# A change to a kernel

A Trainium2 kernel in raw Bass. Each change is traced through the code before it is run; then its result is given, and at the end why.

## The inputs

From the reference program:

~~~python
D_MODEL = 1024
BATCH = 1
SEQ = 256
DEPTH = 2
F32 = jnp.float32
EPS = 1e-6
MEM_LEN = 256
MAX_POS_OFFSET = 1024
SSM_WIDTH = 512
SSM_GROUP = 16
SSM_GROUPS = SSM_WIDTH // SSM_GROUP
SSM_STATE = 64
DT_MIN = 1e-3
DT_MAX = 1e-1
ATT_HEAD_DIM = 64
ATT_SLOTS = 4
DIL_PAIRS = ((128, 1), (512, 4), (2048, 16))
N_DIL = len(DIL_PAIRS)
ATT_HEADS = ATT_SLOTS * N_DIL
ATT_WIDTH = ATT_HEADS * ATT_HEAD_DIM
ATT_OUT = ATT_SLOTS * ATT_HEAD_DIM
BLOCK = 128
ROPE_THETA = 10000.0
X_HEADS = 4
X_HEAD_DIM = 128
X_WIDTH = X_HEADS * X_HEAD_DIM
N_BRANCH = 3
IN_COLS = SSM_WIDTH + 3 * ATT_WIDTH + X_WIDTH + N_BRANCH * D_MODEL
D_FF = 2816
N_EXPERTS = 8
TOP_K = 2
D_FF_EXPERT = 3584
N_DENSE = (DEPTH + 1) // 2
N_MOE = DEPTH // 2
kernel_name = 'hybrid_s5_dilated_memory_moe_block'
~~~

The reference program's inputs, by name, type and shape:

~~~text
x: float32 [1, 256, 1024]
mem: float32 [1, 256, 1024]
positions: int32 [1, 256]
norm_mix: float32 [2, 1024]
w_in: float32 [2, 1024, 6400]
ssm_a_re: float32 [2, 32, 64]
ssm_a_im: float32 [2, 32, 64]
ssm_log_dt: float32 [2, 32]
ssm_b_re: float32 [2, 32, 64, 16]
ssm_b_im: float32 [2, 32, 64, 16]
ssm_c_re: float32 [2, 32, 16, 64]
ssm_c_im: float32 [2, 32, 16, 64]
ssm_d: float32 [2, 512]
ssm_w_glu: float32 [2, 512, 1024]
w_ssm_out: float32 [2, 512, 1024]
att_q_norm: float32 [2, 64]
att_k_norm: float32 [2, 64]
w_att_out: float32 [2, 256, 1024]
norm_mem: float32 [2, 1024]
w_mem_kv: float32 [2, 1024, 1024]
mem_q_norm: float32 [2, 128]
mem_k_norm: float32 [2, 128]
w_mem_out: float32 [2, 512, 1024]
w_o: float32 [2, 1024, 1024]
norm_ffn: float32 [2, 1024]
ffn_w_gate: float32 [1, 1024, 2816]
ffn_w_up: float32 [1, 1024, 2816]
ffn_w_down: float32 [1, 2816, 1024]
moe_w_router: float32 [1, 1024, 8]
moe_w_gate: float32 [1, 8, 1024, 3584]
moe_w_up: float32 [1, 8, 1024, 3584]
moe_w_down: float32 [1, 8, 3584, 1024]
~~~

## The kernel

This version passes the check below. Parts that the changes do not touch are left out, as marked.

~~~python
import math
from contextlib import ExitStack
import numpy as np
import concourse.bass as bass
from concourse import mybir
F32 = mybir.dt.float32
F32R = mybir.dt.float32r
I32 = mybir.dt.int32
ALU = mybir.AluOpType
ACT = mybir.ActivationFunctionType
AX = mybir.AxisListType
P = 128
BANK = 512
# ... lines 14 to 21 left out
def decoder_trunk(nc, x_in, mem_in, positions, norm_mix, w_in, a_re, a_im, log_dt, b_re, b_im,
# ... lines 23 to 25 left out
    _, SEQ, D = x_in.shape
    MEM = mem_in.shape[1]
    L = norm_mix.shape[0]
    C = SEQ // P
    KD = D // P
# ... lines 31 to 41 left out
    SPAN = 128
# ... lines 43 to 50 left out
    NE = router.shape[2]
# ... lines 52 to 54 left out
    KT = TILE // BANK
# ... lines 56 to 58 left out
    KV_TILES, IN_FULL = 4, COLS // BANK
    MIX_TILES = KV_TILES + 2 * IN_FULL + 1 + 2 + 2 + 1 + 2 + 4
    NF = FF // 256
    FFN_TILES = 3 * NF
# ... lines 63 to 68 left out
    def sem(name):
        if name not in sems:
            sems[name] = ctx.enter_context(nc.semaphore(name))
        return sems[name]
    def buffers(stack):
        return lambda name, shape, dt=F32: stack.enter_context(nc.sbuf_tensor(name, shape, dt))
    with ctx:
        sb = buffers(ctx)
        ps = ctx.enter_context(nc.psum_tensor("ps", [P, 8, BANK], F32))
# ... lines 78 to 83 left out
        h_hi = renamed("h_hi", [P, C, D], F32R)
# ... lines 85 to 90 left out
        with ExitStack() as idle_ring:
            aT_last = buffers(idle_ring)("aT_last", [P, 2, BANK], F32R)
            h_lo = buffers(idle_ring)("h_lo", [P, C, D], F32R)
            xe = buffers(idle_ring)("xe", [P, KD, 2 * P])
# ... lines 95 to 97 left out
        ones = sb("ones", [P, P])
        before = sb("before", [P, P])
        ramp_i = sb("ramp_i", [P, SEQ], I32)
        ramp = sb("ramp", [P, SEQ])
# ... lines 102 to 104 left out
        gains = par[:, 0:3 * L * KD].rearrange("p (i l k) -> p i l k", i=3, l=L)
        dsk = par[:, 3 * L * KD:3 * L * KD + L * KS].rearrange("p (l q) -> p l q", l=L)
        gmq = par[:, NPAR - 2 * L:NPAR].rearrange("p (g l) -> p l g", g=2)
        ss = sb("ss", [P, 4])
        rs = sb("rs", [P, 4])
# ... lines 110 to 182 left out
        ffn = ExitStack()
        fb = buffers(ffn)
        hi = fb("hi", [P, H, TILE], F32R)
        lo = fb("lo", [P, H, TILE], F32R)
        aT_hi = fb("aT_hi", [P, BANK], F32R)
        aT_lo = fb("aT_lo", [P, BANK], F32R)
        gate_act = fb("gate_act", [P, BANK])
        act_out = fb("act_out", [P, BANK])
        dense_only = ExitStack()
# ... lines 192 to 198 stand in the diff
        y_lo = fb("y_lo", [P, D], F32R)
        disp_plain = renamed("disp_plain", [P, C, 2, P], F32)
        disp = fb("disp", [P, C, 2, P], F32R)
        dispT = fb("dispT", [P, C * P], F32R)
# ... lines 203 to 209 stand in the diff
        most = fb("most", [P, 1], I32)
        ffn.close()
        TURNS = MOE_TILES // RM
        def expert_tile(p):
            return ring_e[:, p % RM, :] if p % RM < RM - 1 else hT[:].rearrange("p k t -> p (k t)")
# ... lines 215 to 217 left out
        def spread(a, axis, n):
            a = a.unsqueeze(axis)
            shape = list(a.shape)
            shape[axis] = n
            return a.to_broadcast(shape)
# ... lines 223 to 278 left out
        COL_TILES = 2 + IN_FULL + 1 + 2 + 1 + 3 * 2 + 2
# ... lines 280 to 303 left out
            return sem(name), count + l * {"columns_done": COL_TILES}.get(name, MIDDLE)
# ... lines 305 to 323 left out
        def batches_to(l, name):
            n = KD // 2 + l * sum(b for _, b in BATCHES)
            for key, b in BATCHES:
                n += 0 if l > 0 and key in ("ssm", "b", "b2", "c") else b
                if key == name:
                    return n
# ... lines 330 to 360 left out
                        sp.wait_ge(sem(name), count + (0 if n < BASE[1] + R else {"columns_done": COL_TILES}.get(name, MIDDLE)))
# ... lines 362 to 439 left out
            sp.wait_ge(sem("routed"), 1)
# ... lines 441 to 449 left out
        def _(pool):
            built = sem("pool_chain")
            n = [0]
            def chain(ins):
                n[0] += 1
                ins.then_inc(built, 1)
                pool.wait_ge(built, n[0])
# ... lines 457 to 524 left out
            for c in range(C):
                chain(nc.gpsimd.memset(gmask(c, 0), 0.0))
                chain(nc.gpsimd.affine_select(out=gmask(c, 0), in_=gmask(c, 0), compare_op=ALU.is_ge, fill=NEG,
                                              base=SPAN - c * P, pattern=[[1, (c + 1) * P]], channel_multiplier=-1))
            pool.wait_ge(sem("grid_ready"), 1)
            for c in range(C):
                for g in range(NG):
                    last = nc.gpsimd.affine_select(out=gmask(c, g), in_=gmask(c, g), compare_op=ALU.is_ge, fill=NEG,
                                                   base=c * P, pattern=[[-1, (c + 1) * P]], channel_multiplier=1)
# ... lines 534 to 544 left out
            rsqrt_mean(rs[:, 0:C], ss[:, 0:C], D, (sem("mem_squared"), 1), sem("mem_rs"))
            for l in range(L):
                if l == 0:
                    second_input(0)
                rsqrt_mean(rs[:, 2:2 + C], ss[:, 2:2 + C], D, (sem("x_squared"), 2 * l + 1), sem("x_rs"))
# ... lines 550 to 552 left out
                for v in range(NV):
                    if l == 0 and v == 1:
                        pool.wait_ge(sem("rope_ready"), 1)
                        pool.wait_ge(params, 16 * 2 * L)
# ... lines 557 to 560 left out
                    if v == 3 and l == 0:
                        pool.wait_ge(sem("qk_squared"), 1)
                        chain(nc.gpsimd.tensor_scalar(flat(rqk), flat(rqk), 1.0 / HD, EPS, ALU.mult, ALU.add))
                        for heads, done in ((slice(0, HEADS), "q_rs"), (slice(HEADS, 2 * HEADS), "qk_rs")):
                            nc.gpsimd.tensor_tensor(rqk2[:, :, heads], rqk[:, :, heads],
                                                    half_neg[:, 0:C * HEADS].rearrange("p (c h) -> p c h", c=C),
                                                    ALU.pow).then_inc(sem(done), 1)
# ... lines 568 to 570 left out
                        continue
                    w = wv[v % 2]
                    pool.wait_ge(sem("states_turned"), NV * l + v + 1)
                    nc.gpsimd.tensor_tensor(w[:, :, 0, :], wc[:, :, 0, :], wp[:, :, 1, :], ALU.subtract)
                    nc.gpsimd.tensor_tensor(w[:, :, 1, :], wc[:, :, 1, :], wp[:, :, 0, :], ALU.add).then_inc(
# ... lines 576 to 581 stand in the diff
                    ssm_zeros(1)
                    second_input(1)
                    second_output(1)
                    rotary_gains(1)
        @block.tensor
        def _(pe):
# ... lines 588 to 615 left out
            def part(n, i, tiles, lhs, k_tile, width=BANK, between=None):
                pair = 2 * (acc[0] % 2)
                if acc[0] >= 2 and i == 0:
                    pe.wait_ge(sem("columns_used"), acc[0] - 1)
                w_hi, w_lo = split_weights(n + i, width, 1)
                for c in range(C):
# ... lines 622 to 628 left out
                                             first, end)
                    if c == 0 and between is not None:
                        between()
                if i < tiles - 1:
                    last.then_inc(sem("middle_tiles_used"), 1)
# ... lines 634 to 640 stand in the diff
                w_hi, w_lo = split_weights(n + 2 * i + half)
                for c in range(C):
                    for k in range(KT):
# ... lines 644 to 649 stand in the diff
            def block_pairs(src, k0, k1, wait):
                for k in range(k0, k1, 2):
                    batch([src[:, c, (k + i) * P:(k + i + 1) * P] for i in range(2) for c in range(C)], wait)
            def mixer(l):
# ... lines 654 to 672 left out
                block_pairs(x, 0, KD, (sem("x_loaded"), 16) if l == 0 else (sem("x_ready"), 1))
# ... lines 674 to 678 left out
                pe.wait_ge(sem("transposed_used"), batches_to(l, "h"))
# ... lines 680 to 693 left out
                    pe.wait_ge(sem("columns_used"), acc[0])
# ... lines 695 to 712 left out
                def rotated_input(v):
# ... lines 714 to 719 left out
                    for r in range(2):
                        col = SEQ + r * HALF
                        for late in range(2):
                            for s, j in enumerate(visit_groups(v)):
                                o = 32 * s
                                u = step_of(uT[o:o + 32, j // 4, :], "p (k m) -> p m k")
                                if late:
                                    last = nc.tensor.matmul(ps[:, 4 + s, col + 1:col + HALF], bT2[o:o + 32, j // 4, r, :],
                                                            u[:, 1, 0:HALF - 1], start=False, stop=True,
                                                            skip_group_check=True)
# ... lines 730 to 733 left out
                def direct_output(v):
                    if v < NV - 1:
                        pe.wait_ge(sem("bu_used"), NV * l + v + 2)
                    nc.tensor.matmul(step_of(ps[:, 6 + v % 2, 0:SEQ], "p (k m) -> p m k")[:, 1, :], mT[:, v, :],
                                     step_of(uT[:, v, :], "p (k m) -> p m k")[:, 1, :], start=True, stop=False,
                                     skip_group_check=True)
# ... lines 740 to 779 left out
                    head_blocks(z, MQ0, XH, (sem("columns_used"), all_columns))
# ... lines 781 to 827 left out
                        pe.wait_ge(sem("columns_used"), acc[0] - 1)
# ... lines 829 to 838 left out
                        last.then_inc(sem("columns_done"), 1)
# ... lines 840 to 862 left out
                            pe.wait_ge(sem("columns_used"), acc[0] - 1)
# ... lines 864 to 870 left out
                            last.then_inc(sem("columns_done"), 1)
                            narrow = narrow_rows(0)
                        elif t == "out":
                            pe.wait_ge(sem("columns_used"), COL_TILES * l + SOUT_COL)
# ... lines 875 to 885 left out
                pe.wait_ge(sem("transposed_used"), batches_to(l, "att_out"))
                w_hi, w_lo = split_weights(n + 2, D)
                for half in range(2):
                    pair = 2 * (acc[0] % 2)
                    pe.wait_ge(sem("columns_used"), acc[0] - 1)
# ... lines 891 to 897 left out
                    last.then_inc(sem("columns_done"), 1)
                pe.wait_ge(sem("transposed_used"), batches_to(l, "mem_out"))
                part(n + 3, 0, 1, omT, KS)
                part(n + 4, 0, 1, omT, KS, between=lambda: block_pairs(merged, 0, KT, (sem("merged_ready"), 2 * l + 1)))
                n += 5
                pe.wait_ge(sem("transposed_used"), batches_to(l, "mem_out") + 2)
                out_half_part(n, 0, 0)
                block_pairs(merged, KT, KD, (sem("merged_ready"), 2 * l + 2))
# ... lines 906 to 912 stand in the diff
                return (hi[:, m % H, :].rearrange("p (k n) -> p k n", n=width),
                        lo[:, m % H, :].rearrange("p (k n) -> p k n", n=width))
            def dense():
                def hidden(m, half, shift=0, between=None, bank=0):
# ... lines 917 to 952 left out
                hidden(0, 0, between=lambda: block_pairs(x, KT, KD, (sem("x_mixed"), 1)))
# ... lines 954 to 983 left out
                step(NF - 1, 3 * (NF - 2), NF)
                down(NF, FFN_TILES - 1, 0, False, True, lhs=(end_hi, end_lo))
            def experts():
                def keep_busy(count):
# ... lines 988 to 1017 stand in the diff
                            for c in range(C):
                                last = nc.tensor.matmul(o, part_[:, c, k * P:(k + 1) * P],
                                                        disp[:, c].rearrange("p i s -> p (i s)"),
                                                        start=i == 0 and c == 0, stop=i == 1 and c == C - 1,
                                                        skip_group_check=True)
                    last.then_inc(sem("gathered"), 1)
                def hidden(bank, m, shift, expert_=None):
                    for i in range(2):
                        if expert_ is not None:
                            pe.wait_ge(sem("xe_ready"), 2 * expert_ + 1 + i)
# ... lines 1028 to 1061 left out
                def expert(pair, odd, last_one):
# ... lines 1063 to 1072 left out
                    def step(f, shift, first, between=None, gathers=None):
# ... lines 1074 to 1076 left out
                        if gathers == 1:
                            pe.wait_ge(sem("xe_scaled"), 2 * pair + 3)
# ... lines 1079 to 1092 left out
                    for c, half in ADD_BY_HALVES if last_one else ADD_BY_ROWS:
                        if (c, half) == (0, 0) and last_one:
                            pe.wait_ge(sem("y_half_ready"), e // NE + 1)
                        elif c == 0 and half == (1 if last_one else 0):
                            pe.wait_ge(sem("y_ready"), e + 1)
                        t = slice(c * P, (c + 1) * P)
                        o = ps[:, ADD_BANKS[2 * c + half], :]
                        d = slice(half * BANK, (half + 1) * BANK)
                        nc.tensor.matmul(o, dispT[:, t], y_hi[:, d], start=True, stop=False)
                        nc.tensor.matmul(o, dispT[:, t], y_lo[:, d], start=False, stop=True).then_inc(
# ... lines 1103 to 1121 stand in the diff
                    else:
                        gather(pair0, 0)
                        gather(pair0, 1, 4)
                    gate_first(2 * pair0)
                    if pair0 == 0:
                        for p in range(NE // 2 - 1):
                            expert(p, 0, False)
                            expert(p, 1, False)
                    else:
                        with pe.Fori(0, NE // 2 - 1) as p:
                            expert(p + pair0, 0, False)
                            expert(p + pair0, 1, False)
                    expert(NE // 2 - 1 + pair0, 0, False)
                    expert(NE // 2 - 1 + pair0, 1, True)
                one_pass(0)
                pe.wait_ge(sem("routed"), 1)
# ... lines 1138 to 1146 left out
        def _(act):
            emptied = [0]
            cols = [0]
# ... lines 1150 to 1175 left out
                act.wait_ge(sem("columns_done"), cols[0] + 1)
# ... lines 1177 to 1188 left out
                last.then_inc(sem("columns_used"), 1)
            def sum_squares(slot, src, done, junk=h):
                for c in range(C):
                    last = nc.scalar.activation(junk[:, c, 0:D], src[:, c, :], ACT.Square,
                                                accum_out=ss[:, slot + c:slot + c + 1])
                last.then_inc(sem(done), 1)
# ... lines 1195 to 1216 left out
            def mixer(l):
                if l > 0:
                    act.wait_ge(sem("x_ready"), l)
                if l == 0:
# ... lines 1221 to 1223 left out
                    for q in range(0, KD, 2):
# ... lines 1225 to 1228 left out
                        for i in range(2):
                            last = nc.scalar.activation(xT_hi[:, q + i, :], b[:, i * SEQ:(i + 1) * SEQ], ACT.Copy,
                                                        scale=gains[:, 1, 0, q + i:q + i + 1])
# ... lines 1232 to 1244 left out
                def input_transposed():
                    for q in range(0, KD, 2):
                        act.wait_ge(sem("transposed"), emptied[0] + 1)
                        b = ps[:, 4 + emptied[0] % 4, :]
                        for i in range(2):
                            last = nc.scalar.activation(in_hi[:, q + i, :], b[:, i * SEQ:(i + 1) * SEQ], ACT.Copy,
                                                        scale=gains[:, 0, l, q + i:q + i + 1])
# ... lines 1252 to 1255 left out
                    act.wait_ge(sem("columns_done"), cols[0] + 1)
# ... lines 1257 to 1260 left out
                    last.then_inc(sem("columns_used"), 1)
# ... lines 1262 to 1347 left out
                        act.wait_ge(sem("columns_used"), cols[0])
# ... lines 1349 to 1401 left out
                for s in range(UNITS + 2):
# ... lines 1403 to 1413 left out
                    elif s < UNITS:
                        c, hd = (s - ATT_UNITS) // 2, (s - ATT_UNITS) % 2 * 2
                        act.wait_ge(sem("max_ready"), UNITS * l + s + 1)
                        for i in range(2):
                            last = nc.scalar.activation(
                                pr[:, s % 2, i * MEM:(i + 1) * MEM], ps[:, 4, i * MEM:(i + 1) * MEM], ACT.Exp,
                                scale=scale_mq[:, c, hd + i:hd + i + 1], bias=rm[:, 0, c, hd + i:hd + i + 1],
                                accum_out=rm[:, 1, c, hd + i:hd + i + 1])
# ... lines 1422 to 1428 left out
                                act.wait_ge(sem("columns_done"), cols[0] + 1)
                                act.wait_ge(sem("columns_used"), cols[0])
                                pair = 2 * (cols[0] % 2)
                                nc.scalar.activation(sig, ps[:, pair:pair + 2, :], ACT.Sigmoid).then_inc(
                                    sem("columns_used"), 1)
                            cols[0] += 1
                        elif t == "transposes":
                            act.wait_ge(sem("columns_done"), cols[0] + 1)
# ... lines 1437 to 1441 left out
                            act.wait_ge(sem("columns_used"), cols[0])
# ... lines 1443 to 1451 left out
                act.wait_ge(sem("columns_used"), COL_TILES * l + FIRST_OUT)
# ... lines 1453 to 1483 left out
            def dense():
                def split(m, shift, after=True, pair=None):
                    n = MIX_TILES + m
                    up = None if pair is None else (up_full[n % R], 16 * pair)
                    hi_part(ring[:, n % R, :], (full[n % R], 16 * (n // R + 1 + shift)), m, 3 * shift, after, up)
                for half in range(2):
                    act.wait_ge(sem("columns_done"), COL_TILES - 1 + half)
                    split(half, 0, False, 1)
                    for q in range(half * KT, (half + 1) * KT, 2):
                        act.wait_ge(sem("transposed"), emptied[0] + 1)
                        b = ps[:, 4 + emptied[0] % 4, :]
                        for i in range(2):
                            last = nc.scalar.activation(hT_hi[:, q + i, :], b[:, i * SEQ:(i + 1) * SEQ], ACT.Copy,
                                                        scale=gains[:, 2, 0, q + i:q + i + 1])
                        last.then_inc(sem("hT_hi_ready"), 1)
                        emptied[0] += 1
                act.wait_ge(sem("x_mixed"), 1)
                load_rates(nc.scalar, 1)
                sum_squares(2, x, "x_squared")
                def silu(gate_done, bank=0):
                    act.wait_ge(sem("split_used"), gate_done)
                    for c in range(C):
                        o = slice(c * 256, (c + 1) * 256)
                        last = nc.scalar.activation(gate_act[:, o], ps[:, bank + c, 0:256], ACT.Silu,
                                                    scale=rs[:, 2 + c:3 + c])
# ... lines 1509 to 1556 left out
                split(FFN_TILES - 1, 0)
                act_hi(NF, end_hi)
                for i in range(2):
                    act.wait_ge(sem("split_used"), FFN_TILES - 2 + i)
                    weights_high(1)
            def experts():
# ... lines 1563 to 1586 stand in the diff
                    nc.scalar.activation(xe_hi[:, k], xe[:, k, odd * P:(odd + 1) * P], ACT.Copy).then_inc(
                        sem("xe_hi_ready"), 1)
                def expert(pair, odd, last_one):
                    e = 2 * pair + odd
                    a0 = NF + NFE * e
                    s0 = MOE_TILES * e
                    M = FFN_TILES
# ... lines 1594 to 1597 left out
                    def act_hi(a, down_done, dst=aT_hi):
                        act.wait_ge(sem("actT_done"), a)
                        act.wait_ge(sem("split_used"), down_done)
                        nc.scalar.activation(dst[:, 0:BANK], ps[:, 2, :], ACT.Copy).then_inc(sem("aT_hi_ready"), 1)
# ... lines 1602 to 1623 left out
                    if last_one:
                        rest = slice(BANK, D)
                        act.wait_ge(sem("y_half_done"), e // NE + 1)
                        nc.scalar.activation(y_hi[:, 0:BANK], ps[:, 4, :], ACT.Copy).then_inc(sem("y_half_hi_ready"), 1)
                    act.wait_ge(sem("split_used"), M + s0 + MOE_TILES)
                    nc.scalar.activation(y_hi[:, rest], flat_banks(4, 2)[:, rest], ACT.Copy).then_inc(
                        sem("y_hi_ready"), 1)
                    if not last_one:
                        split(2, e + 1)
                def one_pass(pair0):
                    base = 2 * pair0
# ... lines 1635 to 1642 stand in the diff
                    expert(NE // 2 - 1 + pair0, 0, False)
                    expert(NE // 2 - 1 + pair0, 1, True)
                one_pass(0)
                act.wait_ge(sem("routed"), 1)
                busiest = act.value_load(most[0:1, 0:1])
                with act.If(busiest > P):
                    one_pass(NE // 2)
# ... lines 1650 to 1654 left out
        def _(dve):
            done = sem("vector_chain")
            n = [0]
            V = nc.vector
            def chain(ins):
                n[0] += 1
                ins.then_inc(done, 1)
                dve.wait_ge(done, n[0])
# ... lines 1663 to 1892 left out
                    dve.wait_ge(sem("columns_used"), COL_TILES * l + 2 + (3, 4)[i])
# ... lines 1894 to 1927 left out
            def attention(l):
# ... lines 1929 to 1941 left out
                for s in range(UNITS + 2):
# ... lines 1943 to 1977 left out
                        dve.wait_ge(sem("columns_used"), COL_TILES * l + VALUE_COL - 1)
                        dve.wait_ge(sem("columns_done"), COL_TILES * l + VALUE_COL)
                        pair = 2 * ((VALUE_COL - 1) % 2)
                        V.tensor_tensor(sout, ps[:, pair:pair + 2, :], sig, ALU.mult).then_inc(sem("columns_used"), 1)
                        dve.wait_ge(sem("columns_used"), COL_TILES * l + VALUE_COL)
                        V.memset(stat[:, 0, 3:4], 0.0).then_inc(sem("glu_done"), 1)
                    if s >= 1 and FILL[s - 1][0] == "transposes":
                        dve.wait_ge(sem("soT_hi_ready"), l + 1)
                        pair = 2 * ((SOUT_COL - 1) % 2)
                        V.tensor_tensor(flat(soT_lo), ps[:, pair:pair + 2, :].rearrange("p b n -> p (b n)"),
                                        flat(soT_hi).bitcast(F32), ALU.subtract).then_inc(sem("columns_used"), 1)
            cols = [0]
            def gate_of(b, half):
                return z[:, :, GATE0 + b * D + half * BANK:GATE0 + b * D + (half + 1) * BANK]
            def gated(b, half):
                dve.wait_ge(sem("columns_done"), cols[0] + 1)
# ... lines 1994 to 1996 left out
                V.tensor_tensor(dst, ps[:, pair:pair + 2, :], g, ALU.mult).then_inc(sem("columns_used"), 1)
                cols[0] += 1
            def add_branch(b, half):
                o = slice(half * BANK, (half + 1) * BANK)
                dve.wait_ge(sem("columns_used"), cols[0])
# ... lines 2002 to 2006 left out
            def residual(l, half):
                dve.wait_ge(sem("columns_done"), cols[0] + 1)
                pair = 2 * (cols[0] % 2)
                o = slice(half * BANK, (half + 1) * BANK)
                cols[0] += 1
                V.tensor_tensor(x[:, :, o], ps[:, pair:pair + 2, :], x[:, :, o], ALU.add).then_inc(
# ... lines 2013 to 2018 stand in the diff
                operand_low(oT, 0, 2, batches_to(l, "mem_qk"))
                dve.wait_ge(sem("ssm_gate_ready"), l + 1)
                gated(0, 0)
                operand_low(omT, 0, XH, batches_to(l, "att_out"))
# ... lines 2023 to 2042 left out
            def lo_part(src, m, shift):
                dve.wait_ge(sem("hi_ready"), m + 1 + shift)
                last = V.tensor_tensor(lo[:, m % H, :], src, hi[:, m % H, :].bitcast(F32), ALU.subtract)
                last.then_inc(sem("lo_ready"), 1)
# ... lines 2047 to 2054 left out
            def dense():
                def split(m, shift):
                    n_ = MIX_TILES + m
                    lo_part(ring[:, n_ % R, :], m, 3 * shift)
# ... lines 2059 to 2114 left out
                split(FFN_TILES - 1, 0)
                act_low(NF, end_hi, end_lo)
                weights_low(1, 2)
                dve.wait_ge(sem("split_used"), FFN_TILES)
                for c in range(C):
                    last = V.tensor_tensor(x[:, c, :], ps[:, 4 + 2 * c:6 + 2 * c, :].rearrange("p b n -> p (b n)"),
                                           x[:, c, :], ALU.add)
# ... lines 2122 to 2135 stand in the diff
                other = spread(lg[:], 2, NE)
                for c in range(C):
                    V.tensor_tensor(cmp_[:, 1, c], other[:, c], mine[:, c], ALU.is_equal)
                for c in range(C):
                    last = V.tensor_tensor(cmp_[:, 0, c], other[:, c], mine[:, c], ALU.is_gt)
# ... lines 2141 to 2172 stand in the diff
            def experts():
                route()
# ... lines 2175 to 2188 stand in the diff
                    V.tensor_tensor(xe_lo[:, k], xe[:, k, odd * P:(odd + 1) * P], xe_hi[:, k].bitcast(F32),
                                    ALU.subtract).then_inc(sem("xe_ready"), 1)
                def split(p, e):
                    lo_part(expert_tile(p), FFN_TILES + p, MOE_TILES * e)
                def add_rows(e_here, e, order=ADD_BY_ROWS):
                    dve.wait_ge(sem("added"), 4 * e + 1)
                    for i, (c, half) in enumerate(order):
                        o = slice(half * BANK, (half + 1) * BANK)
                        dve.wait_ge(sem("combined"), 4 * e + i + 1)
                        V.scalar_tensor_tensor(x[:, c, o], ps[:, ADD_BANKS[2 * c + half], :],
                                               gate[:, c, bass.ds(e_here, 1)], x[:, c, o], ALU.mult,
                                               ALU.add).then_inc(sem("added"), 1)
                def expert(e_here, pair, odd, first_one, last_one):
# ... lines 2202 to 2214 left out
                    if ahead_:
                        dve.wait_ge(sem("gathered"), 2 * pair + 2)
# ... lines 2217 to 2238 left out
                    if last_one:
                        rest = slice(BANK, D)
                        dve.wait_ge(sem("y_half_hi_ready"), e // NE + 1)
                        V.tensor_tensor(y_lo[:, 0:BANK], y[:, 0:BANK], y_hi[:, 0:BANK].bitcast(F32),
                                        ALU.subtract).then_inc(sem("y_half_ready"), 1)
                    dve.wait_ge(sem("y_hi_ready"), e + 1)
                    V.tensor_tensor(y_lo[:, rest], y[:, rest], y_hi[:, rest].bitcast(F32),
                                    ALU.subtract).then_inc(sem("y_ready"), 1)
# ... lines 2247 to 2249 left out
                        split(2, e + 1)
                def one_pass(pair0):
                    base = 2 * pair0
                    dispatch(0)
# ... lines 2254 to 2267 stand in the diff
                        expert(2 * p, p + pair0, 0, False, False)
# ... lines 2269 to 2276 stand in the diff
                    V.tensor_scalar(slot_of[:], slot_of[:], float(P), None, ALU.subtract).then_inc(sem("slots_moved"), 1)
                    dve.wait_ge(sem("slots_moved"), 1)
                    one_pass(NE // 2)
                    V.memset(rstat[:, 0:1], 0.0).then_inc(sem("x_final"), 1)
# ... lines 2281 to 2311 left out
~~~

## The check

Each version is built for the chip and then run in the instruction-level simulator with its race detector on. The run must end, and the outputs must be finite and agree with the reference within bounds. A version can fail by a data race, a semaphore race, a deadlock, NaN or inf, wrong values, a read of memory that it has not written, or a refusal by the build. The simulator fills memory that was never written with NaN and refuses most reads of bytes that still belong to an earlier tile.

## Change 1, to the kernel above

~~~diff
--- before.py
+++ after.py
@@ -192,7 +192,10 @@
         hT_hi = buffers(dense_only)("hT_hi", [P, KD, SEQ], F32R)
         hT_lo = buffers(dense_only)("hT_lo", [P, KD, SEQ], F32R)
         dense_only.close()
-        fb("idle", [P, KD, P])
+        before_r = fb("before_r", [P, P], F32R)
+        ones_r = fb("ones_r", [P, P], F32R)
+        slot_ramp = fb("slot_ramp", [P, P])
+        fb("idle", [P, KD - 3, P])
         xe_hi = fb("xe_hi", [P, KD, P], F32R)
         xe_lo = fb("xe_lo", [P, KD, P], F32R)
         y_hi = fb("y_hi", [P, D], F32R)
@@ -203,7 +206,8 @@
         lg = fb("lg", [P, C, NE])
         cmp_ = fb("cmp", [P, 2, C, NE, NE])
         tie = fb("tie", [P, NE, NE])
-        sel = fb("sel", [P, C, NE])
+        sel = fb("sel", [P, C, NE], F32R)
+        rank = fb("rank", [P, C, NE])
         gate = fb("gate", [P, C, NE])
         slot_of = fb("slot_of", [P, C, NE + 1])
         rstat = fb("rstat", [P, 8])
@@ -576,6 +580,9 @@
                         sem("states_ready"), 1)
                 rsqrt_mean(flat(scale_mq), rm[:, 0].rearrange("p c h -> p (c h)"), 1, (sem("mq_squared"), l + 1),
                            sem("mq_rs"), XD * EPS)
+                if l == L - 1:
+                    pool.wait_ge(sem("x_squared"), 2 * L)
+                    chain(nc.gpsimd.tensor_tensor(ss[:, 2:2 + C], ss[:, 2:2 + C], ss[:, 0:C], ALU.add))
                 rsqrt_mean(rs[:, 2:2 + C], ss[:, 2:2 + C], D, (sem("x_squared"), 2 * l + 2), sem("x_rs"))
                 if l == 0:
                     load_matrices(nc.gpsimd, 1)
@@ -634,7 +641,7 @@
                 else:
                     acc[0] += 1
                     last.then_inc(sem("columns_done"), 1)
-            def out_half_part(n, i, half, between=None):
+            def out_half_part(n, i, half, between=None, rows_done=None):
                 if i == 0:
                     pe.wait_ge(sem("columns_used"), acc[0] + half - 1)
                 pair = 2 * ((acc[0] + half) % 2)
@@ -644,6 +651,8 @@
                         kk, t = i * KT + k, slice(c * P, (c + 1) * P)
                         last = split_product(ps[:, pair + c, :], xT_hi[:, kk, t], xT_lo[:, kk, t], w_hi[:, k, :],
                                              w_lo[:, k, :], kk == 0, kk == KD - 1)
+                    if c == 0 and rows_done is not None:
+                        last.then_inc(rows_done, 1)
                     if c == 0 and between is not None:
                         between()
                 last.then_inc(sem("middle_tiles_used" if i == 0 else "columns_done"), 1)
@@ -906,7 +915,8 @@
                 out_half_part(n, 0, 1)
                 pe.wait_ge(sem("transposed_used"), batches_to(l, "merged"))
                 out_half_part(n, 1, 0)
-                out_half_part(n, 1, 1, between=lambda: block_pairs(x, 0, KT, (sem("x_half_ready"), l + 1)))
+                out_half_part(n, 1, 1, between=lambda: block_pairs(x, 0, KT, (sem("x_half_ready"), l + 1)),
+                              rows_done=sem("first_rows_mixed") if l > 0 else None)
                 acc[0] += 2
             def split_tile(m, width, shift=0):
                 pe.wait_ge(sem("lo_ready"), m + 1 + shift)
@@ -988,30 +998,35 @@
                     for _ in range(count):
                         nc.tensor.matmul(ps[:, 2, 0:P], ident[:], ident[:], start=True, stop=True)
                 pe.wait_ge(sem("router_loaded"), 16)
-                for half in range(2):
-                    if half == 1:
-                        block_pairs(x, KT, KD, (sem("x_mixed"), 2))
-                        keep_busy(4)
-                    pe.wait_ge(sem("transposed_used"), batches_to(1, "ffn") - 2 + 2 * half)
-                    if half == 0:
-                        pe.wait_ge(sem("columns_used"), COL_TILES * L - 1)
+                def logits(k0, k1):
                     for c in range(C):
-                        for k in range(half * KT, (half + 1) * KT):
+                        for k in range(k0, k1):
                             last = nc.tensor.matmul(ps[:, LOGIT_BANKS[c], 0:NE], hT[:, k, c * P:(c + 1) * P],
                                                     rt[:, k, :], start=k == 0, stop=k == KD - 1, skip_group_check=True)
+                    return last
+                pe.wait_ge(sem("transposed_used"), batches_to(1, "ffn") - 2)
+                pe.wait_ge(sem("columns_used"), COL_TILES * L - 1)
+                logits(0, KT)
+                for q in range(2):
+                    block_pairs(x, KT + 2 * q, KT + 2 * q + 2, (sem("x_last_parts"), q + 1))
+                for q in range(2):
+                    pe.wait_ge(sem("transposed_used"), batches_to(1, "ffn") - 1 + q)
+                    last = logits(KT + 2 * q, KT + 2 * q + 2)
                 last.then_inc(sem("logits_done"), 1)
-                keep_busy(8)
+                keep_busy(4)
+                pe.wait_ge(sem("places_operands_ready"), 1)
                 pe.wait_ge(sem("selected"), 1)
-                nc.tensor.matmul(ps[:, 3, 0:NE], before[:], sel[:, 0, :], start=True, stop=True)
-                nc.tensor.matmul(ps[:, 3, NE:2 * NE], before[:], sel[:, 1, :], start=True, stop=False)
-                nc.tensor.matmul(ps[:, 3, NE:2 * NE], ones[:], sel[:, 0, :], start=False, stop=True)
-                nc.tensor.matmul(ps[:, 3, 2 * NE:3 * NE], ones[:], sel[:, 0, :], start=True, stop=False)
-                nc.tensor.matmul(ps[:, 3, 2 * NE:3 * NE], ones[:], sel[:, 1, :], start=False,
+                nc.tensor.matmul(ps[:, 3, 0:NE], before_r[:], sel[:, 0, :], start=True, stop=True)
+                nc.tensor.matmul(ps[:, 3, NE:2 * NE], before_r[:], sel[:, 1, :], start=True, stop=False)
+                nc.tensor.matmul(ps[:, 3, NE:2 * NE], ones_r[:], sel[:, 0, :], start=False,
+                                 stop=True)
+                nc.tensor.matmul(ps[:, 3, 2 * NE:3 * NE], ones_r[:], sel[:, 0, :], start=True, stop=False)
+                nc.tensor.matmul(ps[:, 3, 2 * NE:3 * NE], ones_r[:], sel[:, 1, :], start=False,
                                  stop=True).then_inc(sem("places_done"), 1)
-                keep_busy(6)
+                keep_busy(4)
                 def gather(pair, half, bank=6):
                     pe.wait_ge(sem("dispatch_ready"), pair + 1)
-                    pe.wait_ge(sem("h_ready"), 1)
+                    pe.wait_ge(sem("h_ready"), C)
                     for k in range(half * KT, (half + 1) * KT):
                         o = ps[:, bank + k % KT // 2, k % 2 * 2 * P:(k % 2 + 1) * 2 * P]
                         for i, part_ in enumerate((h_hi, h_lo)):
@@ -1103,19 +1118,19 @@
                             sem("combined"), 1)
                 def first_gather():
                     pe.wait_ge(sem("dispatch_ready"), 1)
-                    pe.wait_ge(sem("h_hi_ready"), 1)
-                    for i, part_ in enumerate((h_hi, h_lo)):
-                        if i == 1:
-                            pe.wait_ge(sem("h_ready"), 1)
-                        for k in range(KD):
-                            o = ps[:, 6 - k // KT * 2 + k % KT // 2, k % 2 * 2 * P:(k % 2 + 1) * 2 * P]
+                    pe.wait_ge(sem("h_hi_ready"), C)
+                    for half in range(2):
+                        for i, part_ in enumerate((h_hi, h_lo)):
                             for c in range(C):
-                                last = nc.tensor.matmul(o, part_[:, c, k * P:(k + 1) * P],
-                                                        disp[:, c].rearrange("p i s -> p (i s)"),
-                                                        start=i == 0 and c == 0 and k % 2 == 0,
-                                                        stop=i == 1 and c == C - 1, skip_group_check=True)
-                            if i == 1 and k % KT == KT - 1:
-                                last.then_inc(sem("gathered"), 1)
+                                if i == 1 and half == 0:
+                                    pe.wait_ge(sem("h_ready"), c + 1)
+                                for k in range(half * KT, (half + 1) * KT):
+                                    o = ps[:, 6 - 2 * half + k % KT // 2, k % 2 * 2 * P:(k % 2 + 1) * 2 * P]
+                                    last = nc.tensor.matmul(o, part_[:, c, k * P:(k + 1) * P],
+                                                            disp[:, c].rearrange("p i s -> p (i s)"),
+                                                            start=i == 0 and c == 0 and k % 2 == 0,
+                                                            stop=i == 1 and c == C - 1, skip_group_check=True)
+                        last.then_inc(sem("gathered"), 1)
                 def one_pass(pair0):
                     if pair0 == 0:
                         first_gather()
@@ -1563,24 +1578,42 @@
                 def split(p, e):
                     hi_part(expert_tile(p), (full_e[p % RM], 16 * (TURNS * e + p // RM + 1)), FFN_TILES + p,
                             MOE_TILES * e)
+                nc.scalar.activation(before_r[:], before[:], ACT.Copy)
+                nc.scalar.activation(ones_r[:], ones[:], ACT.Copy).then_inc(sem("places_operands_ready"), 1)
+                act.wait_ge(sem("columns_done"), COL_TILES * L - 1)
+                split(0, 0)
+                def half_squares(half, done):
+                    o = slice(half * BANK, (half + 1) * BANK)
+                    for c in range(C):
+                        last = nc.scalar.activation(h[:, c, o], x[:, c, o], ACT.Square,
+                                                    accum_out=ss[:, 2 * half + c:2 * half + c + 1])
+                    last.then_inc(sem(done), 1)
                 for q in range(0, KT, 2):
                     from_batch(pairs(hT, q, lambda k: gains[:, 2, 1, k:k + 1]))
-                act.wait_ge(sem("columns_done"), COL_TILES * L)
-                split(0, 0)
+                act.wait_ge(sem("x_half_ready"), L)
+                half_squares(0, "x_half_squared")
                 for q in range(KT, KD, 2):
                     from_batch(pairs(hT, q, lambda k: gains[:, 2, 1, k:k + 1]))
-                act.wait_ge(sem("x_mixed"), L)
-                sum_squares(2, x, "x_squared")
-                split(1, 0)
+                act.wait_ge(sem("x_last_parts"), 2)
+                half_squares(1, "x_squared")
                 act.wait_ge(sem("x_rs"), 2 * L)
                 for c in range(C):
-                    last = nc.scalar.activation(h_hi[:, c, :], x[:, c, :], ACT.Copy, scale=rs[:, 2 + c:3 + c])
-                last.then_inc(sem("h_hi_ready"), 1)
+                    nc.scalar.activation(h_hi[:, c, :], x[:, c, :], ACT.Copy, scale=rs[:, 2 + c:3 + c]).then_inc(
+                        sem("h_hi_ready"), 1)
+                act.wait_ge(sem("columns_done"), COL_TILES * L)
+                split(1, 0)
                 act.wait_ge(sem("logits_ready"), 1)
                 for c in range(C):
                     last = nc.scalar.activation(lg[:, c, :], lg[:, c, :], ACT.Exp, scale=rs[:, 2 + c:3 + c])
                 last.then_inc(sem("routes_exp"), 1)
-                split(2, 0)
+                def first_high(half):
+                    act.wait_ge(sem("gathered"), half + 1)
+                    for k in range(half * KT, (half + 1) * KT):
+                        o = k % 2 * 2 * P
+                        last = nc.scalar.activation(xe_hi[:, k], ps[:, 6 - 2 * half + k % KT // 2, o:o + P], ACT.Copy,
+                                                    scale=gains[:, 2, 1, k:k + 1])
+                        if k % 2 == 1:
+                            last.then_inc(sem("xe_hi_ready" if k % KT == KT - 1 else "first_bank_high"), 1)
                 def gathered_high(pair, odd, half):
                     k = slice(half * KT, (half + 1) * KT)
                     act.wait_ge(sem("xe_scaled"), 2 * pair + 1 + half)
@@ -1635,8 +1668,12 @@
                     if base:
                         for i in range(3):
                             split(i, base)
-                    for half in range(2):
-                        gathered_high(pair0, 0, half)
+                        for half in range(2):
+                            gathered_high(pair0, 0, half)
+                    else:
+                        first_high(0)
+                        split(2, 0)
+                        first_high(1)
                     for p in range(NE // 2 - 1):
                         expert(p + pair0, 0, False)
                         expert(p + pair0, 1, False)
@@ -2013,6 +2050,15 @@
                     sem("columns_used"), 1)
                 dve.wait_ge(sem("columns_used"), cols[0])
                 V.memset(mark[:], 0.0).then_inc(sem("x_mixed" if half else "x_half_ready"), 1)
+            def last_residual():
+                pair = 2 * (cols[0] % 2)
+                dve.wait_ge(sem("first_rows_mixed"), 1)
+                V.tensor_tensor(x[:, 0, BANK:D], ps[:, pair, :], x[:, 0, BANK:D], ALU.add)
+                dve.wait_ge(sem("columns_done"), cols[0] + 1)
+                for q in range(2):
+                    o = slice(q * BANK // 2, (q + 1) * BANK // 2)
+                    xo = x[:, 1, BANK:D][:, o]
+                    V.tensor_tensor(xo, ps[:, pair + 1, o], xo, ALU.add).then_inc(sem("x_last_parts"), 1)
             def merge(l):
                 cols[0] = COL_TILES * l + FIRST_OUT
                 weights_low(l)
@@ -2122,14 +2168,14 @@
                 last.then_inc(sem("x_ready"), 1)
                 dve.wait_ge(sem("x_ready"), 1)
             def route():
-                for c in range(1):
-                    V.memset(slot_of[:], -1.0)
+                V.memset(slot_of[:], 0.0)
+                V.tensor_scalar(slot_ramp[:], ramp[:, 0:P], 1.0, None, ALU.add)
                 V.memset(tie[:], 0.0)
                 chain(V.memset(rstat[:], 0.0))
                 for e in range(1, NE):
                     last = V.memset(tie[:, e, 0:e], 1.0)
-                residual(1, 1)
                 lo_part(expert_tile(0), FFN_TILES, 0)
+                last_residual()
                 dve.wait_ge(sem("logits_done"), 1)
                 chain(V.tensor_copy(lg[:], ps[:, LOGIT_BANKS[0]:LOGIT_BANKS[0] + C, 0:NE]))
                 mine = spread(lg[:], 3, NE)
@@ -2141,32 +2187,31 @@
                 chain(last)
                 chain(V.tensor_tensor(cmp_[:, 1], cmp_[:, 1], spread(tie[:], 1, C), ALU.mult))
                 chain(V.tensor_tensor(cmp_[:, 0], cmp_[:, 0], cmp_[:, 1], ALU.add))
-                chain(V.tensor_reduce(sel[:], cmp_[:, 0], AX.X, ALU.add))
-                last = V.tensor_scalar(sel[:], sel[:], 2.0, None, ALU.is_lt)
-                last.then_inc(sem("selected"), 1)
+                chain(V.tensor_reduce(rank[:], cmp_[:, 0], AX.X, ALU.add))
+                V.tensor_scalar(sel[:], rank[:], 2.0, None, ALU.is_lt).then_inc(sem("selected"), 1)
                 dve.wait_ge(sem("selected"), 1)
                 chain(V.tensor_reduce(rstat[:, 0:2], lg[:], AX.X, ALU.max))
                 V.tensor_tensor(lg[:], lg[:], spread(rstat[:, 0:2], 2, NE), ALU.subtract).then_inc(
                     sem("logits_ready"), 1)
+                normed_rows_low(0)
                 dve.wait_ge(sem("places_done"), 1)
-                where = slot_of[:, :, 0:NE]
-                chain(V.tensor_scalar(where, ps[:, 3, 0:C * NE].rearrange("p (c e) -> p c e", c=C), 1.0, None, ALU.add))
-                chain(V.tensor_tensor(where, where, sel[:], ALU.mult))
-                chain(V.tensor_scalar(where, where, 1.0, None, ALU.subtract))
+                chain(V.scalar_tensor_tensor(out=slot_of[:, :, 0:NE],
+                                             in0=ps[:, 3, 0:C * NE].rearrange("p (c e) -> p c e", c=C), scalar=1.0,
+                                             in1=sel[:].bitcast(F32), op0=ALU.add, op1=ALU.mult))
+            def busiest_expert():
+                dve.wait_ge(sem("places_done"), 1)
                 chain(V.tensor_reduce(rstat[:, 4:5], ps[:, 3, 2 * NE:3 * NE], AX.X, ALU.max))
-                last = V.tensor_copy(most[:], rstat[:, 4:5])
-                last.then_inc(sem("routed"), 1)
+                V.tensor_copy(most[:], rstat[:, 4:5]).then_inc(sem("routed"), 1)
                 V.memset(rstat[:, 5:6], 0.0).then_inc(sem("added"), 1)
-            def normed_rows_low():
+            def normed_rows_low(c):
                 dve.wait_ge(sem("x_rs"), 2 * L)
-                dve.wait_ge(sem("h_hi_ready"), 1)
-                for c in range(C):
-                    last = V.scalar_tensor_tensor(out=h_lo[:, c, :], in0=x[:, c, :], scalar=rs[:, 2 + c:3 + c],
-                                                  in1=h_hi[:, c, :].bitcast(F32), op0=ALU.mult, op1=ALU.subtract)
-                last.then_inc(sem("h_ready"), 1)
+                dve.wait_ge(sem("h_hi_ready"), c + 1)
+                V.scalar_tensor_tensor(out=h_lo[:, c, :], in0=x[:, c, :], scalar=rs[:, 2 + c:3 + c],
+                                       in1=h_hi[:, c, :].bitcast(F32), op0=ALU.mult, op1=ALU.subtract).then_inc(
+                                           sem("h_ready"), 1)
             def route_weights():
                 dve.wait_ge(sem("routes_exp"), 1)
-                chain(V.tensor_tensor(gate[:], lg[:], sel[:], ALU.mult))
+                chain(V.tensor_tensor(gate[:], lg[:], sel[:].bitcast(F32), ALU.mult))
                 chain(V.tensor_reduce(rstat[:, 2:4], gate[:], AX.X, ALU.add))
                 chain(V.reciprocal(rstat[:, 2:4], rstat[:, 2:4]))
                 chain(V.tensor_tensor(gate[:], gate[:], spread(rstat[:, 2:4], 2, NE), ALU.mult))
@@ -2175,14 +2220,30 @@
                 def dispatch(e):
                     for i in range(2):
                         for c in range(C):
-                            last = V.tensor_scalar(disp[:, c, i, :], ramp[:, 0:P], slot_of[:, c, bass.ds(e + i, 1)], None,
-                                                   ALU.is_equal)
+                            last = V.tensor_scalar(disp[:, c, i, :], slot_ramp[:], slot_of[:, c, bass.ds(e + i, 1)],
+                                                   None, ALU.is_equal)
                     last.then_inc(sem("dispatch_ready"), 1)
                 def scale_gathered(pair, half, bank=6):
                     k = slice(half * KT, (half + 1) * KT)
                     dve.wait_ge(sem("gathered"), 2 * pair + 1 + half)
                     V.tensor_tensor(xe[:, k], ps[:, bank:bank + 2, :].rearrange("p b (k t) -> p (b k) t", t=2 * P),
                                     spread(gains[:, 2, 1, k], 2, 2 * P), ALU.mult).then_inc(sem("xe_scaled"), 1)
+                def first_low(half):
+                    for k in range(half * KT, (half + 1) * KT):
+                        if k % KT == 0:
+                            dve.wait_ge(sem("first_bank_high"), half + 1)
+                        elif k % KT == 2:
+                            dve.wait_ge(sem("xe_hi_ready"), half + 1)
+                        o = k % 2 * 2 * P
+                        last = V.scalar_tensor_tensor(out=xe_lo[:, k], in0=ps[:, 6 - 2 * half + k % KT // 2, o:o + P],
+                                                      scalar=gains[:, 2, 1, k:k + 1], in1=xe_hi[:, k].bitcast(F32),
+                                                      op0=ALU.mult, op1=ALU.subtract)
+                    last.then_inc(sem("xe_ready"), 1)
+                def first_odd(half):
+                    k = slice(half * KT, (half + 1) * KT)
+                    b = ps[:, 6 - 2 * half:8 - 2 * half, :].rearrange("p b (k t) -> p (b k) t", t=2 * P)
+                    V.tensor_tensor(xe[:, k, P:2 * P], b[:, :, P:2 * P], spread(gains[:, 2, 1, k], 2, P),
+                                    ALU.mult).then_inc(sem("xe_scaled"), 1)
                 def gathered_low(e, odd, half):
                     k = slice(half * KT, (half + 1) * KT)
                     dve.wait_ge(sem("xe_hi_ready"), 2 * e + 1 + half)
@@ -2254,14 +2315,19 @@
                     if base:
                         for i in range(3):
                             split(i, base)
+                        for half in range(2):
+                            scale_gathered(pair0, half, 6 - 2 * half)
+                            gathered_low(base, 0, half)
                     else:
-                        normed_rows_low()
+                        normed_rows_low(1)
+                        split(1, 0)
+                        first_low(0)
+                        first_low(1)
+                        split(2, 0)
+                        for half in range(2):
+                            first_odd(half)
+                        busiest_expert()
                         route_weights()
-                    for half in range(2):
-                        scale_gathered(pair0, half, 6 - 2 * half)
-                        gathered_low(base, 0, half)
-                        if not base:
-                            lo_part(expert_tile(1 + half), FFN_TILES + 1 + half, 0)
                     expert(0, pair0, 0, True, False)
                     expert(1, pair0, 1, False, False)
                     with dve.Fori(1, NE // 2 - 1) as p:
@@ -2269,8 +2335,8 @@
                         expert(2 * p + 1, p + pair0, 1, False, False)
                     expert(NE - 2, NE // 2 - 1 + pair0, 0, False, False)
                     expert(NE - 1, NE // 2 - 1 + pair0, 1, False, True)
+                one_pass(0)
                 dve.wait_ge(sem("routed"), 1)
-                one_pass(0)
                 busiest = dve.value_load(most[0:1, 0:1])
                 with dve.If(busiest > P):
                     dve.wait_ge(sem("stored"), 16 * 2)
~~~

### Trace

1. The hunks, in order.
- 192: "idle" shrinks to KD-3 blocks; new before_r, ones_r (F32R), slot_ramp.
- 203: sel becomes F32R; new rank.
- 576: Pool, last layer, waits x_squared 2L and adds ss[:, 0:C] into ss[:, 2:2+C].
- 634, 644, 906: new semaphore first_rows_mixed on the last matmul of c == 0.
- 988: logits() split; x blocks wait x_last_parts; places matmuls take F32R operands; gather waits h_ready C.
- 1103: first_gather reordered to half, i, c, k; banks 6, 7, 4, 5.
- 1563, 1635: ACT copies, half_squares, per-row h_hi_ready, first_high from PSUM.
- 2013: last_residual.
- 2122, 2141: slots shifted by one, rank, busiest_expert, per-row normed_rows_low.
- 2175, 2254: first_low, first_odd, new order in one_pass.
- 2269: the routed wait moves below one_pass(0).

2. Space. Three [P, P] buffers of 512 B replace three of the KD = 8 idle blocks, so that span is unchanged. rank adds 2*8*4 = 64 B. The three buffers begin where dense_only closed, on hT_hi's bytes. hT_hi is read by dense() in layer 0; the new writes sit in experts() after the layer 1 mixer on ACT and DVE, whose mixer waits follow PE's dense work. Whether a left-out rename uses these bytes in mixer(1) is not printed.

3. Sums of squares. L = 2, C = 2. half_squares(0) writes ss[:, 0:2] and increments x_half_squared. half_squares(1) writes ss[:, 2:4] and increments x_squared, which keeps its count at 4 as the removed sum_squares(2, x, "x_squared") did. Pool runs `pool.wait_ge(sem("x_squared"), 2 * L)` and then reads ss[:, 0:2]. No printed line waits on x_half_squared. Is the write of ss[:, 0:2] ordered before Pool's read? Both writers are ACT activations, and the wait is on a later ACT instruction's completion. The Trainium skill, "PSUM — Partial Sum Buffer", states that the ScalarE queue is strict FIFO and that an increment attached to an engine instruction fires on its completion. The same form, an increment on `last` only, covers the c loop in sum_squares. Between the two calls stand from_batch activations and a wait. The read is covered by the later increment. The add is chained, so rsqrt_mean sees the sum; the divisor stays D.

4. Earlier readers of ss[:, 0:2]: the mem rsqrt_mean at Pool's start, long finished. The junk output h[:, c, o] is written in halves; half 0 is now written after x_half_ready 2, earlier than the old x_mixed wait. h is also renamed h_hi; what else aliases h at the end of mixer(1) is left out. By x_half_ready 2, DVE has seen columns_done 2*COL_TILES-1, but `out_half_part(n, 1, 1)` may still run, reading xT_hi, xT_lo and weights. Whether these alias h cannot be read from the printed lines. The later h_hi write waits x_rs 4, which follows x_squared 4.

5. last_residual. With T = 2*COL_TILES, cols[0] = T-1 on entry, as the removed residual(1, 1) had it. first_rows_mixed fires on the kk = 7 matmul of c = 0, bank pair. DVE reads bank pair while PE runs `between()` (banks 4 to 7) and c = 1 (bank pair+1): different banks. `last` of c = 0 had no increment before, so it carries one only. The c = 0 add has no increment; x_last_parts 1 comes on the next DVE instruction, which covers it by the in-order form of step 3. q = 0 writes x[:, 1, 512:768]; PE's `block_pairs(x, 4, 6)` reads columns 512:768 of both rows after x_last_parts 1. q = 1 writes 768:1024, read by blocks 6, 7 after count 2. ACT waits for 2 before half_squares(1). The slices match.

6. Waits and increments lost with residual(1, 1): columns_used no longer reaches T and x_mixed stays 1. Printed waits: PE columns_used T-1, x_mixed 1 in dense; the two waits on x_mixed 2 are removed. PE's later writes into the pair banks: logits(0, KT) writes LOGIT_BANKS after columns_used T-1, as before, so those are the banks residual(1, 0) freed. COL_TILES depends on the unprinted COLS: IN_COLS 6400 // 512 = 12 gives 26, T-1 = 51, pair 2, banks 2 and 3. keep_busy writes bank 2; its first call now follows logits that follow batches waiting on x_last_parts 1 and 2. So both reads are complete before banks 2 and 3 are rewritten.

7. lo_part moves ahead of last_residual. It waits hi_ready from ACT's split(0, 0), which now waits columns_done T-1 instead of T and stands before ACT's from_batch calls. hi slot FFN_TILES % H, the lo slot and expert_tile(0) could still be in use by the last out tile. hi_part, H and split_weights are left out. split(1, 0) keeps the wait for T, and dense() uses the same staggered waits (`COL_TILES - 1 + half`) for slots 0 and 1, which points to one slot freed per column tile. No cycle: T-1 comes from out_half_part(n, 1, 0), which needs nothing from experts().

8. Places. before_r and ones_r are written by ACT and waited through places_operands_ready. sel is written as F32R by tensor_scalar; F32R outputs from DVE already occur for disp. Output width is 8 columns, 128 partitions. Whether the builder accepts float32r at that width the Trainium skill does not say. Zeros and ones are exact. slot_of = (place+1)*sel, compared with slot_ramp = ramp+1, so unselected entries hold 0 and match nothing; after subtracting 128 they are negative. The slot_ramp and slot_of setup precede `chain(V.memset(rstat...))`. rank is chained before its read.

9. first_gather. half 0: k = 0, 1 in bank 6, k = 2, 3 in bank 7; half 1: banks 4, 5. start is set on k even at i = 0, c = 0. k odd follows with bits clear and overwrites; later trips add. One start per bank: two groups open at once in the same bank × quadrant cannot both start.

10. Banks 4 to 7 read by two engines. ACT half 0: bank 6, first_bank_high 1, bank 7, xe_hi_ready 1. DVE reads bank 6 after first_bank_high 1, bank 7 after xe_hi_ready 1. Half 1 repeats with value 2 on banks 4, 5. ACT is finished with each bank before DVE enters it. first_odd follows both. Counts xe_hi_ready 2, xe_ready 2, xe_scaled 2 and gathered 2 match the old totals.

11. hi and lo order. ACT: split 0, 1, first_high(0), split 2, first_high(1). DVE: lo 0, lo 1, first_low(0), first_low(1), lo 2. ACT's split(1, 0) precedes its logits_ready wait and needs no later DVE work. PE's gate_first may start at xe_ready 1, before first_odd reads banks 4 to 7 and before busiest_expert reads bank 3. Its banks and waits are left out. Bank 3's reader moved later, but added 1 moved with it, and xe_scaled moved with first_odd. The printed lines show no unguarded write there.

12. Weighing. No printed line gives a certain fault. The riskiest new access shown is Pool's read of ss[:, 0:2], closed by `pool.wait_ge(sem("x_squared"), 2 * L)` on the later ACT instruction. Open risks lie in left-out code: PE writes to banks 3 to 7 against the delayed DVE reads, the early split(0, 0), and float32r acceptance. The forecast is a pass, with a data race as the next most likely result.

Verdict before the run: it passes the check (chance of passing: 57 in 100).

### Result

The version passed the check. It also gave the right result on a Trainium2 chip.

## Why change 1 passed

A near version failed with a data race:

~~~text
PsumBankConflict: PSUM bank conflict (core 0): DVE READ(ps) and the earlier Activation READ(ps) both use PSUM bank 6, partitions 0-31, and nothing orders them: the earlier instruction is Activation instruction #740 and engine DVE is only synchronized with Activation instructions through #739.
Prior Instruction I-12778 : ACT Activation out=[dt.float32r@xe_hi_set+128:[[1024, 128], [1, 128]]] in=[dt.float32@ps_set+3328:[[4096, 128], [1, 128]], 0, dt.float32@par_set+41:[[60, 128], [1, 1]], 0] func=ActivationFunctionType.Copy  update:S[first_xe_hi_ready]++1
[cut]
~~~

From that version to this one:

~~~diff
--- before.py
+++ after.py
@@ -1611,7 +1611,8 @@
                     for k in range(half * KT, (half + 1) * KT):
                         o = k % 2 * 2 * P
-                        nc.scalar.activation(xe_hi[:, k], ps[:, 6 - 2 * half + k % KT // 2, o:o + P], ACT.Copy,
-                                             scale=gains[:, 2, 1, k:k + 1]).then_inc(
-                                                 sem("xe_hi_ready" if k % KT == KT - 1 else "first_xe_hi_ready"), 1)
+                        last = nc.scalar.activation(xe_hi[:, k], ps[:, 6 - 2 * half + k % KT // 2, o:o + P], ACT.Copy,
+                                                    scale=gains[:, 2, 1, k:k + 1])
+                        if k % 2 == 1:
+                            last.then_inc(sem("xe_hi_ready" if k % KT == KT - 1 else "first_bank_high"), 1)
                 def gathered_high(pair, odd, half):
                     k = slice(half * KT, (half + 1) * KT)
@@ -2230,8 +2231,8 @@
                 def first_low(half):
                     for k in range(half * KT, (half + 1) * KT):
-                        if k % KT == KT - 1:
+                        if k % KT == 0:
+                            dve.wait_ge(sem("first_bank_high"), half + 1)
+                        elif k % KT == 2:
                             dve.wait_ge(sem("xe_hi_ready"), half + 1)
-                        else:
-                            dve.wait_ge(sem("first_xe_hi_ready"), (KT - 1) * half + k % KT + 1)
                         o = k % 2 * 2 * P
                         last = V.scalar_tensor_tensor(out=xe_lo[:, k], in0=ps[:, 6 - 2 * half + k % KT // 2, o:o + P],
~~~

The fragile place is `first_high` (ACT) and `first_low` (DVE), which both read the first gather straight from PSUM, two values of k per bank. The deciding rule is in the Trainium skill, "PSUM — Partial Sum Buffer": two engines on one bank × quadrant at once collide, read against read and on disjoint columns included. The message applies the same rule.

In the near version every ACT copy incremented a semaphore, and DVE's k = 0 waited only for `first_xe_hi_ready` 1. That ordered the data in `xe_hi[:, 0]` but not the bank. The prior instruction I-12778 is ACT's k = 1 copy: `ps_set+3328` is 6·512 + 256, `xe_hi_set+128` is block 1, and `par_set+41` is (2·2+1)·8 + 1. The DVE read is likely k = 0, columns 0:128 of bank 6, synchronized only through #739, likely the k = 0 copy. DVE's k = 2 against ACT's k = 3 in bank 7 has the same shape (not run).

The passing version increments only under `if k % 2 == 1`, on ACT's last read of each bank. DVE enters bank 6 after `first_bank_high` 1, bank 7 after `xe_hi_ready` 1, and banks 4 and 5 at value 2. `first_odd` comes after both `first_low` calls, so those waits cover it.

The trace in hindsight. Step 10 decided it: it matched each bank to its wait. Step 12 ranked Pool's read of `ss[:, 0:2]` as the riskiest access, while the near version broke at step 10's banks.

Several steps rested on left-out lines: step 4 (h renamed h_hi), step 6 (COLS, LOGIT_BANKS, cols[0] = 51), step 7 (hi_part, H), step 8 (ramp's values) and step 11 (hi_part, gate_first).

The result settles that the build accepts the float32r places matmuls. It also shows that the detector found no race from the early `split(0, 0)` or the delayed reads of banks 3 to 7. The chip run shows right values for that run.

To carry over. When a change makes two engines read the same PSUM result, check that the second engine's wait covers the first engine's last access to that bank, not only the slice whose data it needs. Disjoint columns and read-only access do not exempt a shared bank × quadrant.
